# Transformer block with three attention branches and a convolutional gated FFN

A Trainium2 kernel in raw Bass, and a series of changes to it. Each change is traced through the code, then its result is given.

The kernel normalises 512 tokens of width 1024, runs three attention branches (NSA, DIFF, FOX) with gated merging, then a gated feed-forward network with a three-tap convolution, and adds the residual `hid`. Weight blocks stream from DRAM through three ring slots; scalar copies each `raw` block into `wh`, and vector writes the remainder into `wl` over the same bytes as `raw`. Tensor multiplies each pair of split operands given to `passes` in three matmuls, accumulating in eight PSUM banks that scalar and vector empty. The buffers sit at hand-chosen SBUF offsets and many overlap, so semaphores order their reuse: `psum_full` and `psum_free` count results per bank, while `hi_ready` counts quarters of weight blocks and `lo_ready` and `down_used` count whole ones.

## The inputs

The reference program's inputs, by name, type and shape:

~~~text
x: float32 [1, 512, 1024]
attn_norm_g: float32 [1, 1024]
w_in: float32 [1, 1024, 7456]
nsa_q_g: float32 [1, 64]
nsa_k_g: float32 [1, 3, 64]
cmp_pe: float32 [1, 2, 32, 64]
cmp_w1: float32 [1, 2, 2048, 128]
cmp_w2: float32 [1, 2, 128, 64]
diff_q_g: float32 [1, 64]
diff_k_g: float32 [1, 64]
diff_lam: float32 [1, 4, 64]
diff_subln_g: float32 [1, 128]
fox_q_g: float32 [1, 64]
fox_k_g: float32 [1, 64]
fox_b: float32 [1, 8]
w_br: float32 [1, 3, 512, 1024]
w_o: float32 [1, 1024, 1024]
ffn_norm_g: float32 [1, 1024]
w_up: float32 [1, 1024, 5632]
conv_w: float32 [1, 3, 2816]
conv_b: float32 [1, 2816]
w_down: float32 [1, 2816, 1024]
~~~

## The kernel

This version passes the check below. Parts that the changes do not touch are left out, as marked.

~~~python
import concourse.bass as bass
from concourse import mybir
from contextlib import ExitStack
P = 128
S = 512
D = 1024
HD = 64
TT = S // P
KD = D // P
D_FF = 2816
NF = D_FF // P
NCMP = 31
EPS = 1e-6
LAM_INIT = 0.2
BLOCK = 2048
RING = 3
C_ATTN, C_FFN = 0, 8
C_CONVW = 16
C_CONVB = C_CONVW + 3 * NF
C_SUBLN = C_CONVB + NF
C_QG = C_SUBLN + 1
C_KG = C_QG + 3
C_PE = C_KG + 5
C_LAM = C_PE + 32
C_FOXB = C_LAM + 4 * HD
C_END = C_FOXB + 8
K_ID, K_D, K_W, K_M, K_DC, K_SEL, K_VALID, K_U = 0, 128, 640, 1152, 1280, 1408, 2432, 2433
K_END = 3329
NSA, DIFF, FOX = 0, 1, 2
PROJ = {NSA: ["cmp", "small", "nq0", "nq1", "slc", "win"],
        DIFF: ["dq0", "dq1", "dk0", "dk1", "dv0", "dv1"],
        FOX: ["fq0", "fq1", "fk0", "fk1", "fv0", "fv1"]}
BLOCKS = [(NSA, PROJ[NSA][0])]
# ... lines 34 to 38 left out
BI = {n: i for i, n in enumerate(BLOCKS)}
B_UP = len(BLOCKS)
N_UP = D_FF // 256
B_DOWN = B_UP + 2 * N_UP
N_DOWN = NF // 2
N_BLOCKS = B_DOWN + N_DOWN
assert B_UP % 2 == 0
LN_EXP = "natural_log_exp_and_others"
SLOPES8 = [2.0 ** -(h + 1) for h in range(8)]
def units_of(m):
    if m == NSA:
        return [(k, h, 0, i) for i in range(TT) for h in range(8) for k in ("slc", "win")]
    if m == DIFF:
        return [("diff", h, c, i) for i in range(TT) for h in range(4) for c in range(2)]
    return [("fox", h, 0, i) for i in range(TT) for h in range(8)]
def span(u):
    kind, h, c, i = u
    s0 = max(0, i - 2) * P if kind == "win" else 0
    return s0, (i + 1) * P - s0
GATE_STEPS = KD * 3
FILL = KD * GATE_STEPS
HEAD_FILL = {NSA: 24, DIFF: 4, FOX: 4}
def has_pv(m, q):
    return m != DIFF or q % 2 == 1
def pv_index(m, q):
    return q // 2 if m == DIFF else q
def attention_events(m):
    U = len(units_of(m))
# ... lines 67 to 69 left out
    def put(j, *event):
        at.setdefault(j, []).append(event)
# ... lines 72 to 77 left out
    def put_fill(j, f0, f1):
        put(j, "G", f0, f1)
        for f in range(f0, f1):
            if (f + 1) % (2 * GATE_STEPS) == 0:
                b = BI[(m, "gate0")] + f // (2 * GATE_STEPS) + 2
                for piece in range(4):
                    if m < FOX or b < BI[(m, "gate3")] + 2:
                        put(j + 1 + piece, "W", b, piece)
                        put(j + 2 + piece, "WL", b, piece)
# ... lines 87 to 125 left out
def build(nc, x, wblk, w1, w2, params, consts, out):
    f32, f32r = mybir.dt.float32, mybir.dt.float32r
    ACT, ALU, AX = mybir.ActivationFunctionType, mybir.AluOpType, mybir.AxisListType
    KB = 1024
    place, results = {}, [0] * 8
    def plan(key, bank):
        place[key] = (bank, results[bank])
        results[bank] += 1
    turn = 0
    def plan_t(key):
        nonlocal turn
        plan(key, 4 + turn % 2)
        turn += 1
    T_CHUNKS = {n: [0, 1] for n in ("nq0", "nq1", "slc", "win", "dq0", "dq1", "dk0", "dk1", "fq0", "fq1", "fk0", "fk1")}
    EVENTS = {m: attention_events(m) for m in (NSA, DIFF, FOX)}
    def plan_p(m, name):
        for half in range(1 if name == "small" else 2):
            plan(("P", m, name, half), 6 + half if name == "nq0" else (BI[(m, name)] % 2) * 2 + half)
    for k in range(KD):
        plan(("N", 0, k), k)
    for m in (NSA, DIFF, FOX):
# ... lines 147 to 162 left out
        for e in EVENTS[m]:
# ... lines 164 to 174 left out
            elif e[0] == "O":
                plan(("O", m, e[1]), 2 + pv_index(m, e[1]) % 2)
            elif e[0] == "SC":
                plan(("SC", e[1]), 7)
            elif e[0] == "TC":
                plan_t(("TC", e[1]))
            elif e[0] == "OC":
                plan(("OC", e[1], 0), 2)
                plan(("OC", e[1], 1), 3)
            elif e[0] == "OT":
                plan_t(("OT", m, e[1]))
            elif e[0] == "P":
                name = PROJ[m + 1][0]
                if e[2] == 0:
                    plan(("P", m + 1, name, e[1]), (BI[(m + 1, name)] % 2) * 2 + e[1])
        for c in range(KD):
            plan(("B", m, c), (2, 3, 6, 7, 4, 5, 0, 1)[c])
    for n in range(4):
        for half in range(2):
            plan(("WO", n, half), (n % 2) * 2 + half)
        for k in range(2 * n - 2, 2 * n):
            if k >= 0:
                plan(("N", 1, k), 4 + k % 2)
    plan(("N", 1, 6), 4)
    plan(("N", 1, 7), 5)
    plan(("R",), 6)
    up0 = list(results)
    for b in range(4):
        results[b] += N_UP
    for d in range(KD):
        plan(("Y", d), d)
    for d in range(KD):
        plan(("YT", d), d)
    with ExitStack() as ctx:
        base = -(-nc.sbuf_base // 64) * 64
        used = [0]
        def at(name, shape, dt, off):
            size = 4
            for s in shape[1:]:
                size *= s
            used[0] = max(used[0], off + size)
            return nc.alloc_sbuf_tensor_at(name, shape, dt, offset=base + off)
        aT_h = at("aT_h", [P, KD, S], f32r, 0)
        aT_l = at("aT_l", [P, KD, S], f32r, 16 * KB)
        raw = [at(f"raw{i}", [P, BLOCK], f32, (32 + 8 * i) * KB) for i in range(RING)]
        wl = [at(f"wl{i}", [P, BLOCK], f32r, (32 + 8 * i) * KB) for i in range(RING)]
        wh = [at(f"wh{i}", [P, BLOCK], f32r, (32 + 8 * (RING + i)) * KB) for i in range(2)]
        RX = (32 + 8 * (RING + 2)) * KB
        x0 = at("x0", [P, TT, D], f32, RX)
        nrm = [at(f"nrm{i}", [P, TT, 256], f32, RX + 4 * KB * i) for i in range(2)]
        prob = at("prob", [P, 6, S], f32, RX)
        probT = at("probT", [P, 2, S], f32, RX + 12 * KB)
        bt = at("bt", [P, 2, S], f32, RX + 12 * KB)
        hid = at("hid", [P, TT, D], f32, RX)
        RA = RX + 16 * KB
        stage = at("stage", [P, K_U], f32, RA)
# ... lines 231 to 238 left out
        V = at("V", [P, TT, S], f32, RA + 48 * KB)
# ... lines 240 to 244 left out
        RM = RA + 72 * KB
# ... lines 246 to 256 left out
        sq = at("sq", [P, 2, S], f32, RA + 88 * KB)
        RC = RA + 92 * KB
        slopeI = at("slopeI", [P, 8, P], f32r, RC)
        distD = at("distD", [P, S], f32r, RC + 4 * KB)
        distW = at("distW", [P, S], f32r, RC + 6 * KB)
        causal = at("causal", [P, P], f32r, RC + 8 * KB)
        sel = at("sel", [P, 8, P], f32r, RC + 9 * KB)
        later = at("later", [P, 896], f32, RC + 13 * KB)
        otok = at("otok", [P, 2, S], f32, RC + 13 * KB)
        fT = at("fT", [P, S], f32r, RC + 17 * KB)
        rstdT = at("rstdT", [P, S], f32, RC + 16 * KB)
        ones = at("ones", [P, P], f32, RC + 18 * KB)
        diag = at("diag", [P, TT, P], f32, RA + 82 * KB)
        actT_h = at("actT_h", [P, NF, S], f32r, RA)
        actT_l = at("actT_l", [P, NF, S], f32r, RA + 44 * KB)
        uc = at("uc", [P, 2, S], f32, RA + 88 * KB)
        gl = at("gl", [P, 2, S], f32, RA + 92 * KB)
        av = at("av", [P, 2, S], f32, RA + 96 * KB)
        yT = at("yT", [P, KD, S], f32, 0)
        outt = at("outt", [P, TT, D], f32, 32 * KB)
        RK = RC + 19 * KB
        ident = at("ident", [P, P], f32, RK)
        identr = at("identr", [P, P], f32r, RK + 512)
        par = at("par", [P, C_END], f32, RK + KB)
        RS = RK + KB + -(-4 * C_END // 32) * 32
        so = [RS]
        def small(name, shape, dt=f32):
            t = at(name, shape, dt, so[0])
            n = 4
            for s in shape[1:]:
                n *= s
            so[0] += -(-n // 32) * 32
            return t
        ss = small("ss", [P, TT])
        xss = small("xss", [P, TT, 2])
        sst = small("sst", [P, TT, 4])
        lnv = small("lnv", [P, 16])
        rstd = small("rstd", [P, 16])
# ... lines 295 to 317 left out
        ps = [ctx.enter_context(nc.psum_tensor(f"ps{i}", [P, S], f32)) for i in range(8)]
        def sem(name):
            return ctx.enter_context(nc.semaphore(name))
# ... lines 321 to 360 left out
        def free(eng, key):
            b, r = place[key]
            eng.wait_ge(psum_free[b], r + 1)
        def full(eng, key):
            b, r = place[key]
            eng.wait_ge(psum_full[b], r + 1)
# ... lines 367 to 376 left out
        def used(eng, b):
            if b < B_UP:
                full(eng, last_result[b])
            elif b < B_DOWN:
                i, half = divmod(b - B_UP, 2)
                eng.wait_ge(psum_full[2 * half + 1], up0[2 * half + 1] + i + 1)
            else:
                eng.wait_ge(down_used, b - B_DOWN + 1)
        def bank(key):
            return ps[place[key][0]]
        hi_order = [("N", 0, k) for k in range(KD)]
# ... lines 388 to 396 left out
        QK_CHUNK = {"nq0": 0, "nq1": 2, "slc": 4, "win": 6, "dq0": 0, "dq1": 2, "dk0": 4, "dk1": 6,
                    "fq0": 0, "fq1": 2, "fk0": 4, "fk1": 6}
        GAIN = {"nq0": C_QG, "nq1": C_QG, "slc": C_KG + 1, "win": C_KG + 2, "dq0": C_QG + 1, "dq1": C_QG + 1,
                "dk0": C_KG + 3, "dk1": C_KG + 3, "fq0": C_QG + 2, "fq1": C_QG + 2, "fk0": C_KG + 4, "fk1": C_KG + 4}
        NORM_JOBS = [(m, n) for m in (NSA, DIFF, FOX) for n in PROJ[m] if n in T_CHUNKS]
        NORMS = [n for m, n in NORM_JOBS]
# ... lines 403 to 405 left out
        def operands(m, u):
            kind, h, c, i = u
            if kind in ("slc", "win"):
                kc = (0 if kind == "slc" else 2) + h // 4
                return h, kc
            if kind == "diff":
                h = 2 * h + c
            return h, h
        def unit_no(m, j):
            return sum(len(units_of(q)) for q in range(m)) + j
        def v_cols(u):
            kind, h, c, i = u
            if kind == "slc":
                return h // 4 * 64, 64
            if kind == "win":
                return 128 + h // 4 * 64, 64
            if kind == "diff":
                return h * P, P
            return h * 64, 64
        block = ctx.enter_context(nc.Block())
        @block.sync
        def _(sp):
            xv = x[0].rearrange("(t p) d -> t p d", p=P)
            for t in range(TT):
                sp.dma_start(x0[:, t, :], xv[t]).then_inc(x_in[t], 16)
            sp.dma_start(ident[:, :], consts[:, K_ID:K_ID + P]).then_inc(id_in, 16)
            def load(b, cols=BLOCK):
                if b >= RING:
                    used(sp, b - RING)
                sp.dma_start(raw[b % RING][:, 0:cols], wblk[b, :, 0:cols]).then_inc(raw_in[b % RING], 16)
            load(0)
            sp.dma_start(par[:, :], params).then_inc(par_in, 16)
            load(1, KD * 32)
            sp.dma_start(stage[:, :], consts[:, 0:K_U]).then_inc(const_in, 16)
            sp.dma_start(later[:, :], consts[:, K_U:K_U + 896]).then_inc(const_in, 16)
            load(2)
            load(3)
            sp.dma_start(w1_sb[:, :, :, :], w1).then_inc(cw_in, 16)
            sp.dma_start(w2_sb[:, :, :], w2).then_inc(cw_in, 16)
            for b in range(4, BI[("wo", 2)]):
                load(b)
            sp.wait_ge(merged_ready, 2 * KD)
            sp.dma_start(hid[:, :, :], x[0].rearrange("(t p) d -> p t d", p=P)).then_inc(h_in, 16)
            for b in range(BI[("wo", 2)], N_BLOCKS):
                load(b)
            outv = out[0].rearrange("(t p) d -> p t d", p=P)
            for n in range(4):
                sp.wait_ge(out_ready, 2 * n + 2)
                sp.dma_start(outv[:, :, n * 256:(n + 1) * 256], outt[:, :, n * 256:(n + 1) * 256]).then_inc(out_done, 16)
            sp.wait_ge(out_done, 64)
        @block.scalar
        def _(act):
            links = [0]
            def link(ins):
                links[0] += 1
                ins.then_inc(act_link, 1)
                act.wait_ge(act_link, links[0])
            def split(b, piece=None):
                if b >= 2 and piece in (None, 0):
                    used(act, b - 2)
                if piece in (None, 0):
                    act.wait_ge(raw_in[b % RING], (b // RING + 1) * 16)
                if piece is None:
                    n = KD * 32 if b == BI[(NSA, "small")] else BLOCK
                    nc.scalar.activation(wh[b % 2][:, 0:n], raw[b % RING][:, 0:n], ACT.Copy).then_inc(hi_ready, 4)
                    return
                cols = slice(piece * 512, piece * 512 + 512)
                nc.scalar.activation(wh[b % 2][:, cols], raw[b % RING][:, cols], ACT.Copy).then_inc(hi_ready, 1)
            def take_hi(key, dst, src, scale):
                full(act, key)
                nc.scalar.activation(dst, src, ACT.Copy, scale=scale).then_inc(hi_taken, 1)
            def inv_rms(dst, src, width):
                rows, n = src.shape[0], src.shape[1]
                link(nc.scalar.activation(lnv[0:rows, 0:n], src, ACT.Ln, scale=1.0 / width, bias=epsc[0:rows, :]))
                nc.scalar.activation(dst, lnv[0:rows, 0:n], ACT.Exp, scale=-0.5).then_inc(rstd_ready, 1)
            def post(m, name):
                if name in T_CHUNKS:
# ... lines 483 to 494 left out
                elif name in ("dv0", "dv1", "fv0", "fv1"):
                    vc = 256 * int(name[2])
                    for half in range(2):
                        full(act, ("P", m, name, half))
                        b = place[("P", m, name, half)][0]
                        nc.scalar.activation(V[:, 2 * half:2 * half + 2, vc:vc + 256],
                                             ps[b][:, :].rearrange("p (t c) -> p t c", t=2), ACT.Copy).then_inc(psum_free[b], 1)
            def post_t(m, name):
                if name == "small":
# ... lines 504 to 530 left out
            def compression(name):
# ... lines 532 to 542 left out
                elif name == "nq1":
                    full(act, ("KC",))
                    nc.scalar.activation(ksq[:, :], bank(("KC",))[0:HD, 0:HD], ACT.Square).then_inc(ksq_ready, 1)
                    act.wait_ge(kss_ready, 1)
                    inv_rms(rstd[0:HD, 0:1], kss[:, :], HD)
                elif name == "slc":
                    take_hi(("KCT",), kc_hh[:, :, :], bank(("KCT",))[:, 0:64].rearrange("p (g n) -> p g n", g=2), par[:, C_KG:C_KG + 1])
                    full(act, ("F",))
                    nc.scalar.activation(fT[0:8, :], bank(("F",))[0:8, :], ACT.Copy, scale=-1.0).then_inc(hi_taken, 1)
            nc.scalar.preload_act_table_set(LN_EXP)
            act.wait_ge(eps_set, 1)
# ... lines 554 to 565 left out
            for m in (NSA, DIFF, FOX):
# ... lines 567 to 580 left out
                for e in EVENTS[m]:
# ... lines 582 to 590 left out
                    elif what == "A" and pv_index(m, j) % 2 == 1:
                        s0, n = span(units[j])
                        b = place[("A", m, j)][0]
                        full(act, ("A", m, j))
                        nc.scalar.activation(probT[:, 1, 0:n], ps[b][:, 0:n], ACT.Copy).then_inc(psum_free[b], 1)
                    elif what == "G":
                        for f in range(e[1], e[2]):
# ... lines 598 to 609 left out
                    elif what == "TC":
                        b = place[("TC", j)][0]
                        full(act, ("TC", j))
                        nc.scalar.activation(pcT[:, :, :], ps[b][:, 0:256].rearrange("p (e t) -> p e t", e=2),
                                             ACT.Copy).then_inc(psum_free[b], 1)
                    elif what == "SUB":
                        last = len(units) // TT * (j + 1) - 1
# ... lines 617 to 631 left out
                for c in range(KD):
                    if m == FOX:
                        act.wait_ge(merged_ready, KD + c + 1)
                        nc.scalar.activation(mT_h[:, c, :], merged[:, c, :], ACT.Copy, scale=0.5).then_inc(merged_hi, 1)
                    if c % 4 == 3:
                        split(BI[(m, f"br{c // 4}")] + 2)
            def squares(n):
                for t in range(TT):
                    nc.scalar.activation(sq[:, 0, 0:256], hid[:, t, n * 256:(n + 1) * 256], ACT.Square,
                                         accum_out=sst[:, t, n:n + 1]).then_inc(sst_ready, 1)
                    act.wait_ge(sst_ready, TT * n + t + 1)
            def ffn_hi(k):
                take_hi(("N", 1, k), aT_h[:, k, :], bank(("N", 1, k))[:, :], par[:, C_FFN + k:C_FFN + k + 1])
            nc.scalar.preload_act_table_set(LN_EXP)
            for n in range(4):
# ... lines 647 to 654 left out
            ffn_hi(7)
            squares(3)
            act.wait_ge(sums_ready, 1)
            inv_rms(rstd[:, 0:TT], ss[:, :], D)
            split(BI[("wo", 3)] + 2)
            nc.scalar.preload_act_table(ACT.Gelu_apprx_tanh)
            for i in range(N_UP):
                for c in range(2):
                    act.wait_ge(conv_done, 2 * i + (c + 1))
                    nc.scalar.activation(gl[:, c, :], uc[:, c, :], ACT.Gelu_apprx_tanh).then_inc(gelu_ready, 1)
                    if c == 0:
                        split(B_UP + 2 * i + 2)
                for c in range(2):
                    act.wait_ge(psum_free[2 + c], i + (up0[2 + c] + 1))
                    nc.scalar.activation(actT_h[:, 2 * i + c, :], av[:, c, :], ACT.Copy).then_inc(act_hi, 1)
                split(B_UP + 2 * i + 3)
            for n in range(2, N_DOWN):
                split(B_DOWN + n)
            for d in range(0, KD, 2):
                full(act, ("Y", d))
                b = place[("Y", d)][0]
                nc.scalar.activation(yT[:, d, :], ps[b][:, :], ACT.Copy).then_inc(psum_free[b], 1)
        @block.vector
        def _(dve):
            links = [0]
            def link(ins):
                links[0] += 1
                ins.then_inc(dve_link, 1)
                dve.wait_ge(dve_link, links[0])
            def split(b, piece=None):
                dve.wait_ge(hi_ready, 4 * b + (4 if piece is None else piece + 1))
                if piece is None:
                    cols = slice(0, KD * 32 if b == BI[(NSA, "small")] else BLOCK)
                else:
                    cols = slice(piece * 512, piece * 512 + 512)
                ins = nc.vector.tensor_tensor(wl[b % RING][:, cols], raw[b % RING][:, cols], wh[b % 2][:, cols].bitcast(f32), ALU.subtract)
                if piece in (None, 3):
                    ins.then_inc(lo_ready, 1)
                elif b == 0:
                    ins.then_inc(first_lo, 1)
            def take_lo(key, dst, hi, src, scale):
                dve.wait_ge(hi_taken, hi_at[key])
                b = place[key][0]
                nc.vector.scalar_tensor_tensor(dst, src, scale, hi.bitcast(f32), ALU.mult, ALU.subtract).then_inc(psum_free[b], 1)
            def post(m, name):
                if name in T_CHUNKS:
# ... lines 701 to 704 left out
                    for half in range(2):
                        dve.wait_ge(sq_ready, 2 * q + half + 1)
                        nc.vector.tensor_reduce(hss[:, 2 * half:2 * half + 2, 0:nh],
                                                sq[:, half, 0:2 * w].rearrange("p (t h c) -> p t h c", t=2, c=HD),
                                                AX.X, ALU.add).then_inc(hss_ready, 1)
                    if q >= 2:
                        full(dve, ("T", *NORM_JOBS[q - 2], 1))
# ... lines 712 to 749 left out
            def post_t(m, name):
                if name == "small":
# ... lines 752 to 756 left out
                    fb = par[:, C_FOXB:C_FOXB + 8].unsqueeze(1).to_broadcast([P, TT, 8])
                    nc.vector.tensor_tensor(logf[:, :, :], smallt[:, :, 24:32], fb, ALU.add).then_inc(small_v, 1)
                    lv = par[:, C_LAM:C_LAM + 4 * HD].rearrange("p (a b c) -> p a b c", a=2, b=2)
                    nc.vector.tensor_tensor(lprod[:, :, :], lv[:, :, 0, :], lv[:, :, 1, :], ALU.mult).then_inc(small_v, 1)
                    dve.wait_ge(small_v, 2)
                    nc.vector.tensor_reduce(lamt[:, :], lprod[:, :, :], AX.X, ALU.add).then_inc(small_v, 1)
                    dve.wait_ge(small_a, 1)
                    link(nc.vector.tensor_scalar(gsm[:, :, :], gsm[:, :, :], 1.0, None, ALU.add))
# ... lines 765 to 790 left out
            def compression(name):
                if name == "nq1":
                    dve.wait_ge(ksq_ready, 1)
                    nc.vector.tensor_reduce(kss[:, :], ksq[:, :], AX.X, ALU.add).then_inc(kss_ready, 1)
                    link(nc.vector.memset(vblk[:, :, :], 0.0))
                    full(dve, ("VC",))
# ... lines 797 to 817 left out
            for t in range(TT):
# ... lines 819 to 821 left out
                dve.wait_ge(xsq_ready, 2 * t + 2)
                nc.vector.tensor_tensor(ss[:, t:t + 1], xss[:, t, 0:1], xss[:, t, 1:2], ALU.add).then_inc(x_sums, 1)
                dve.wait_ge(rstd_ready, t + 1)
                nc.vector.tensor_scalar(xn0[:, t, :], x0[:, t, :], rstd[:, t:t + 1], None, ALU.mult).then_inc(xn_ready, 1)
# ... lines 826 to 833 left out
            for m in (NSA, DIFF, FOX):
# ... lines 835 to 846 left out
                for e in EVENTS[m]:
# ... lines 848 to 853 left out
                    if what == "S":
                        full(dve, ("S", m, j))
                        nc.vector.tensor_reduce(nmx[:, j:j + 1], bank(("S", m, j))[:, 0:n], AX.X, ALU.max, negate=True).then_inc(max_ready, 1)
                    elif what == "C":
                        free(dve, ("S", m, j))
                        if m == DIFF:
# ... lines 860 to 863 left out
                            link(nc.vector.tensor_scalar(dst, prob[:, (j - 1) % 4, 0:n], rl[:, j - 1:j], None, ALU.mult))
                            nc.vector.scalar_tensor_tensor(dst, prob[:, j % 4, 0:n], coef[:, j:j + 1], dst, ALU.mult, ALU.add).then_inc(comb_ready, 1)
                        else:
                            link(nc.vector.reciprocal(rl[:, j:j + 1], lsum[:, j:j + 1]))
# ... lines 868 to 874 left out
                    elif what == "O":
# ... lines 876 to 878 left out
                        if m == NSA:
                            free(dve, ("OC", i, h % 2) if kind == "slc" else ("O", m, j - 1))
                            nc.vector.scalar_tensor_tensor(dst, ps[b][:, 0:HD], coef[:, j:j + 1], dst, ALU.mult, ALU.add).then_inc(psum_free[b], 1)
                        elif m == DIFF:
                            nc.vector.tensor_copy(otok[:, i % 2, h * P:(h + 1) * P], ps[b][:, 0:P]).then_inc(psum_free[b], 1)
# ... lines 884 to 910 left out
                    elif what == "SUB":
                        dve.wait_ge(sub_sq, j + 1)
                        nc.vector.tensor_reduce(hss[:, j, :], sq[:, 0, :].rearrange("p (h c) -> p h c", c=P), AX.X, ALU.add).then_inc(sub_sums, 1)
                    elif what == "SUN":
                        dve.wait_ge(rstd_ready, rs_at[("SUB", j)])
# ... lines 916 to 926 left out
                def merged_part(c):
                    dve.wait_ge(merged_hi, c + 1)
                    nc.vector.scalar_tensor_tensor(mT_l[:, c, :], merged[:, c, :], 0.5, mT_h[:, c, :].bitcast(f32), ALU.mult,
                                                   ALU.subtract).then_inc(merged_lo, 1)
                for c in range(KD):
# ... lines 932 to 935 left out
                    if m > NSA and c >= 2:
                        dve.wait_ge(merged_ready, (m - 1) * KD + c - 1)
                    nc.vector.scalar_tensor_tensor(dst, gate[:, c, :], 1.0, ps[pb][:, :], ALU.add, ALU.mult).then_inc(psum_free[pb], 1)
                    if m == FOX and c > 0:
                        merged_part(c - 1)
# ... lines 941 to 944 left out
            def ffn_lo(k):
                take_lo(("N", 1, k), aT_l[:, k, :], aT_h[:, k, :], bank(("N", 1, k))[:, :], par[:, C_FFN + k:C_FFN + k + 1])
            nc.vector.memset(ones[:, :], 1.0).then_inc(diag_ready, 1)
            dve.wait_ge(h_in, 16)
            for n in range(4):
                for half in range(2):
                    full(dve, ("WO", n, half))
                    b = place[("WO", n, half)][0]
                    dst = hid[:, 2 * half:2 * half + 2, n * 256:(n + 1) * 256]
                    nc.vector.tensor_tensor(dst, ps[b][:, :].rearrange("p (t c) -> p t c", t=2), dst, ALU.add).then_inc(psum_free[b], 1)
                for k in range(max(0, 2 * n - 2), 2 * n):
                    ffn_lo(k)
# ... lines 957 to 960 left out
            dve.wait_ge(sst_ready, 4 * TT)
            nc.vector.tensor_reduce(ss[:, :], sst[:, :, :], AX.X, ALU.add).then_inc(sums_ready, 1)
            dve.wait_ge(rstd_ready, rs_at[("N", 1)])
            for t in range(TT):
                nc.vector.tensor_scalar(diag[:, t, :], ident[:, :], rstd[:, t:t + 1], None, ALU.mult).then_inc(diag_ready, 1)
            split(BI[("wo", 3)] + 2)
            full(dve, ("R",))
            nc.vector.tensor_copy(rstdT[:, :], bank(("R",))[:, :]).then_inc(psum_free[6], 1)
            free(dve, ("R",))
            for i in range(N_UP):
                for c in range(2):
# ... lines 972 to 974 left out
                    def tap(j):
                        n = 6 * i + (C_CONVW + 3 * c + j)
                        return par[:, n:n + 1]
                    nc.vector.tensor_scalar(uc[:, c, :], un[:, c, :], tap(2), par[:, 2 * i + (C_CONVB + c):2 * i + (C_CONVB + c) + 1],
                                            ALU.mult, ALU.add).then_inc(conv_step, 1)
                    dve.wait_ge(conv_step, 4 * i + (2 * c + 1))
                    nc.vector.scalar_tensor_tensor(uc[:, c, 1:S], un[:, c, 0:S - 1], tap(1), uc[:, c, 1:S], ALU.mult,
                                                   ALU.add).then_inc(conv_step, 1)
                    dve.wait_ge(conv_step, 4 * i + (2 * c + 2))
                    nc.vector.scalar_tensor_tensor(uc[:, c, 2:S], un[:, c, 0:S - 2], tap(0), uc[:, c, 2:S], ALU.mult,
                                                   ALU.add).then_inc(conv_done, 1)
                dve.wait_ge(conv_done, 2 * i + 2)
                split(B_UP + 2 * i + 2)
                for c in range(2):
                    dve.wait_ge(psum_full[2 + c], i + (up0[2 + c] + 1))
                    dve.wait_ge(glr_ready, 2 * i + (c + 1))
                    nc.vector.tensor_tensor(av[:, c, :], gl[:, c, :], ps[2 + c][:, :], ALU.mult).then_inc(psum_free[2 + c], 1)
                for c in range(2):
                    dve.wait_ge(act_hi, 2 * i + (c + 1))
                    nc.vector.tensor_tensor(actT_l[:, 2 * i + c, :], av[:, c, :], actT_h[:, 2 * i + c, :].bitcast(f32),
                                            ALU.subtract).then_inc(act_lo, 1)
                split(B_UP + 2 * i + 3)
            for n in range(2, N_DOWN):
                split(B_DOWN + n)
            def finish(d):
                full(dve, ("YT", d))
                cols = slice(d * P, (d + 1) * P)
                nc.vector.tensor_tensor(outt[:, :, cols], bank(("YT", d))[:, :].rearrange("p (t c) -> p t c", t=TT), hid[:, :, cols],
                                        ALU.add).then_inc(out_ready, 1)
            for d in range(KD):
                if d % 2 == 1:
                    full(dve, ("Y", d))
                    b = place[("Y", d)][0]
                    nc.vector.tensor_copy(yT[:, d, :], ps[b][:, :]).then_inc(psum_free[b], 1)
                if d >= 2:
                    finish(d - 2)
            finish(KD - 2)
            finish(KD - 1)
        @block.gpsimd
        def _(pool):
            pool.wait_ge(const_in, 32)
            pool.wait_ge(psum_full[7], 1)
            nc.gpsimd.tensor_copy(valid[:, :], stage[:, K_VALID:K_VALID + 1])
            nc.gpsimd.tensor_copy(identr[:, :], stage[:, K_ID:K_ID + P])
            nc.gpsimd.tensor_copy(distD[:, :], stage[:, K_D:K_D + S])
            nc.gpsimd.tensor_copy(distW[:, :], stage[:, K_W:K_W + S])
            nc.gpsimd.tensor_copy(causal[:, :], stage[:, K_M:K_M + P])
            for h in range(8):
                nc.gpsimd.tensor_scalar(biasC[:, :, h, :], stage[:, K_DC:K_DC + P].rearrange("p (t n) -> p t n", t=TT), SLOPES8[h], None, ALU.mult)
            nc.gpsimd.memset(kc_l[:, :, :, :].bitcast(f32), 0.0)
            nc.gpsimd.tensor_copy(sel[:, :, :].rearrange("p h n -> p (h n)"), stage[:, K_SEL:K_SEL + 1024])
            nc.gpsimd.memset(fT[:, :].bitcast(f32), 0.0)
            for h in range(8):
                ins = nc.gpsimd.tensor_scalar(slopeI[:, h, :], stage[:, K_ID:K_ID + P], SLOPES8[h], None, ALU.mult)
            ins.then_inc(const_ready, 1)
            for m in (DIFF, FOX):
                for c in range(KD):
                    free(pool, ("B", m, c))
                    free(pool, ("B", NSA, c))
                    if m == FOX:
                        pool.wait_ge(merged_ready, c + 1)
                    nc.gpsimd.tensor_tensor(merged[:, c, :], merged[:, c, :], bt[:, c % 2, :], ALU.add).then_inc(merged_ready, 1)
            pool.wait_ge(psum_free[6], place[("R",)][1] + 1)
            for i in range(N_UP):
                for c in range(2):
                    pool.wait_ge(gelu_ready, 2 * i + (c + 1))
                    nc.gpsimd.tensor_tensor(gl[:, c, :], gl[:, c, :], rstdT[:, :], ALU.mult).then_inc(glr_ready, 1)
        @block.tensor
        def _(pe):
            def begin(key):
                b, r = place[key]
                if r:
                    pe.wait_ge(psum_free[b], r)
                return ps[b]
            def done(key, ins):
                ins.then_inc(psum_full[place[key][0]], 1)
            def passes(dst, a_h, a_l, b_h, b_l, start, stop):
                nc.tensor.matmul(dst, a_h, b_h, start=start, stop=False)
                nc.tensor.matmul(dst, a_h, b_l, start=False, stop=False)
                return nc.tensor.matmul(dst, a_l, b_h, start=False, stop=stop)
            def weights(b, k, cols):
                pe.wait_ge(lo_ready, b + 1)
                return [w[:, 0:k * cols].rearrange("p (k c) -> p k c", k=k) for w in (wh[b % 2], wl[b % RING])]
            def project(b, keys, tiles=(0, 1)):
                h, l = weights(b, KD, 256)
                for key in keys:
                    half = key[3]
                    bk = begin(key) if 0 in tiles else bank(key)
                    for t in tiles:
                        rows = slice((2 * half + t) * P, (2 * half + t + 1) * P)
                        for k in range(KD):
                            ins = passes(bk[:, t * 256:(t + 1) * 256], aT_h[:, k, rows], aT_l[:, k, rows], h[:, k], l[:, k],
                                         k == 0, k == KD - 1)
                    if 1 in tiles:
                        done(key, ins)
            def transposes(key, blocks):
                bk = begin(key)
                for n, src in enumerate(blocks):
                    ins = nc.tensor.transpose(bk[:, n * P:(n + 1) * P], src, ident[:, :])
                done(key, ins)
# ... lines 1075 to 1264 left out
            def ffn_transposes(k):
                free(pe, ("WO", k // 2, 0))
                free(pe, ("WO", k // 2, 1))
                transposes(("N", 1, k), [hid[:, t, k * P:(k + 1) * P] for t in range(TT)])
            for n in range(4):
# ... lines 1270 to 1282 left out
                for k in range(max(0, 2 * n - 2), 2 * n):
                    ffn_transposes(k)
            def up_chunk(i, b, c, ks=range(KD), first=False):
                blk = B_UP + 2 * i + b
                h, l = [w[:, :].rearrange("p (k c) -> p k c", k=KD) for w in (wh[blk % 2], wl[blk % RING])]
                bk = 2 * b + c
                if ks[0] == 0:
                    pe.wait_ge(psum_free[bk], i + up0[bk])
                cols = slice(c * P, (c + 1) * P)
                for k in ks:
                    if first:
                        free(pe, ("N", 1, k))
                    ins = passes(ps[bk][:, :], h[:, k, cols], l[:, k, cols], aT_h[:, k], aT_l[:, k], k == 0, k == KD - 1)
                if ks[-1] == KD - 1:
                    ins.then_inc(psum_full[bk], 1)
            pe.wait_ge(lo_ready, B_UP + 1)
            up_chunk(0, 0, 0, range(6), first=True)
            ffn_transposes(6)
            ffn_transposes(7)
            up_chunk(0, 0, 1, range(6))
            up_chunk(0, 0, 0, (6, 7), first=True)
            up_chunk(0, 0, 1, (6, 7))
            pe.wait_ge(diag_ready, TT + 1)
            bk = begin(("R",))
            for t in range(TT):
                ins = nc.tensor.matmul(bk[:, t * P:(t + 1) * P], ones[:, :], diag[:, t, :], start=True, stop=True)
            done(("R",), ins)
            pe.wait_ge(lo_ready, B_UP + 2)
            for c in range(2):
                up_chunk(0, 1, c)
            for i in range(1, N_UP):
                for b in range(2):
                    pe.wait_ge(lo_ready, 2 * i + (B_UP + b + 1))
                    for c in range(2):
                        up_chunk(i, b, c)
            def finish(d):
                free(pe, ("Y", d))
                transposes(("YT", d), [yT[:, d, t * P:(t + 1) * P] for t in range(TT)])
            def down(n):
                first, last = n == 0, n == N_DOWN - 1
                blk = B_DOWN + n
                pe.wait_ge(lo_ready, n + (B_DOWN + 1))
                pe.wait_ge(act_lo, 2 * n + 2)
                h, l = [w[:, :].rearrange("p (k c) -> p k c", k=2) for w in (wh[blk % 2], wl[blk % RING])]
                acts = [[t[:, 2 * n + k, :] for t in (actT_h, actT_l)] for k in range(2)]
                for d in range(KD):
                    if first:
                        begin(("Y", d))
                    cols = slice(d * P, (d + 1) * P)
                    for k in range(2):
                        ins = passes(ps[d][:, :], h[:, k, cols], l[:, k, cols], acts[k][0], acts[k][1], first and k == 0, last and k == 1)
                    if last:
                        done(("Y", d), ins)
                        if d >= 2:
                            finish(d - 2)
                if not last:
                    ins.then_inc(down_used, 1)
            for n in range(N_DOWN):
                down(n)
            finish(KD - 2)
            finish(KD - 1)
def pack_params(np, a):
    def cols(v):
        return v.reshape(-1, P).T
    def twice(v):
        return np.concatenate([v, v])[:, None]
    conv = a["conv_w"][0].reshape(3, NF, P).transpose(2, 1, 0).reshape(P, 3 * NF)
    pe = [a["cmp_pe"][0, i].reshape(16, P).T for i in range(2)]
    rows = [np.broadcast_to(v.reshape(1, -1), (P, v.size)) for v in (a["diff_lam"][0], a["fox_b"][0])]
    gains = [a["nsa_q_g"][0], a["diff_q_g"][0], a["fox_q_g"][0], a["nsa_k_g"][0, 0], a["nsa_k_g"][0, 1], a["nsa_k_g"][0, 2],
             a["diff_k_g"][0], a["fox_k_g"][0]]
    parts = [cols(a["attn_norm_g"][0]), cols(a["ffn_norm_g"][0]), conv, cols(a["conv_b"][0]), cols(a["diff_subln_g"][0])]
    out = np.concatenate(parts + [twice(g) for g in gains] + pe + rows, axis=1)
    assert out.shape == (P, C_END)
    return np.ascontiguousarray(out)
def pack_constants(np):
    far = -1e30
    c = np.zeros((P, K_END), np.float32)
    p = np.arange(P)[:, None]
# ... lines 1362 to 1380 left out
    def rows_of(w, k):
        return w.reshape(k, P, -1).transpose(1, 0, 2).reshape(P, -1)
# ... lines 1383 to 1404 left out
def kernel(**inputs):
# ... lines 1406 to 1418 left out
    args = [nc.dram_tensor(n, v.shape, mybir.dt.from_np(v.dtype), kind="ExternalInput").ap() for n, v in arrays.items()]
    args.append(nc.dram_tensor("out", (1, S, D), mybir.dt.float32, kind="ExternalOutput").ap())
# ... lines 1421 to 1424 left out
~~~

## The check

Each version is built for the chip and then run in the instruction-level simulator with its race detector on. The run must end, and the outputs must be finite and agree with the reference within bounds. A version can fail by a data race (a PSUM bank conflict among them), a semaphore race, a deadlock, NaN or inf, wrong values, a read of memory that it has not written, or a refusal by the build. The simulator fills memory that was never written with NaN and refuses most reads of bytes that still belong to an earlier tile.

## Change 1, to the kernel above

~~~diff
--- before.py
+++ after.py
@@ -203,8 +203,6 @@
         results[b] += N_UP
     for d in range(KD):
         plan(("Y", d), d)
-    for d in range(KD):
-        plan(("YT", d), d)
     with ExitStack() as ctx:
         base = -(-nc.sbuf_base // 64) * 64
         used = [0]
@@ -272,8 +270,7 @@
         uc = at("uc", [P, 2, S], f32, RA + 88 * KB)
         gl = at("gl", [P, 2, S], f32, RA + 92 * KB)
         av = at("av", [P, 2, S], f32, RA + 96 * KB)
-        yT = at("yT", [P, KD, S], f32, 0)
-        outt = at("outt", [P, TT, D], f32, 32 * KB)
+        outt = at("outt", [P, TT, D], f32, 0)
         RK = RC + 19 * KB
         ident = at("ident", [P, P], f32, RK)
         identr = at("identr", [P, P], f32r, RK + 512)
@@ -449,10 +446,11 @@
             for b in range(BI[("wo", 2)], N_BLOCKS):
                 load(b)
             outv = out[0].rearrange("(t p) d -> p t d", p=P)
-            for n in range(4):
-                sp.wait_ge(out_ready, 2 * n + 2)
-                sp.dma_start(outv[:, :, n * 256:(n + 1) * 256], outt[:, :, n * 256:(n + 1) * 256]).then_inc(out_done, 16)
-            sp.wait_ge(out_done, 64)
+            for d in range(KD):
+                t, cols = d // 2, slice(d % 2 * S, d % 2 * S + S)
+                sp.wait_ge(out_ready, d + 1)
+                sp.dma_start(outv[:, t, cols], outt[:, t, cols]).then_inc(out_done, 16)
+            sp.wait_ge(out_done, 16 * KD)
         @block.scalar
         def _(act):
             links = [0]
@@ -670,10 +668,6 @@
                 split(B_UP + 2 * i + 3)
             for n in range(2, N_DOWN):
                 split(B_DOWN + n)
-            for d in range(0, KD, 2):
-                full(act, ("Y", d))
-                b = place[("Y", d)][0]
-                nc.scalar.activation(yT[:, d, :], ps[b][:, :], ACT.Copy).then_inc(psum_free[b], 1)
         @block.vector
         def _(dve):
             links = [0]
@@ -996,20 +990,10 @@
                 split(B_UP + 2 * i + 3)
             for n in range(2, N_DOWN):
                 split(B_DOWN + n)
-            def finish(d):
-                full(dve, ("YT", d))
-                cols = slice(d * P, (d + 1) * P)
-                nc.vector.tensor_tensor(outt[:, :, cols], bank(("YT", d))[:, :].rearrange("p (t c) -> p t c", t=TT), hid[:, :, cols],
-                                        ALU.add).then_inc(out_ready, 1)
             for d in range(KD):
-                if d % 2 == 1:
-                    full(dve, ("Y", d))
-                    b = place[("Y", d)][0]
-                    nc.vector.tensor_copy(yT[:, d, :], ps[b][:, :]).then_inc(psum_free[b], 1)
-                if d >= 2:
-                    finish(d - 2)
-            finish(KD - 2)
-            finish(KD - 1)
+                t, cols = d // 2, slice(d % 2 * S, d % 2 * S + S)
+                full(dve, ("Y", d))
+                nc.vector.tensor_tensor(outt[:, t, cols], bank(("Y", d))[:, :], hid[:, t, cols], ALU.add).then_inc(out_ready, 1)
         @block.gpsimd
         def _(pool):
             pool.wait_ge(const_in, 32)
@@ -1315,9 +1299,6 @@
                     pe.wait_ge(lo_ready, 2 * i + (B_UP + b + 1))
                     for c in range(2):
                         up_chunk(i, b, c)
-            def finish(d):
-                free(pe, ("Y", d))
-                transposes(("YT", d), [yT[:, d, t * P:(t + 1) * P] for t in range(TT)])
             def down(n):
                 first, last = n == 0, n == N_DOWN - 1
                 blk = B_DOWN + n
@@ -1328,19 +1309,17 @@
                 for d in range(KD):
                     if first:
                         begin(("Y", d))
-                    cols = slice(d * P, (d + 1) * P)
+                    rows, cols = slice(d // 2 * P, d // 2 * P + P), slice(d % 2 * S, d % 2 * S + S)
                     for k in range(2):
-                        ins = passes(ps[d][:, :], h[:, k, cols], l[:, k, cols], acts[k][0], acts[k][1], first and k == 0, last and k == 1)
+                        f = 2 * n + k
+                        ins = passes(ps[d][:, :], actT_h[:, f, rows], actT_l[:, f, rows], h[:, k, cols], l[:, k, cols],
+                                     first and k == 0, last and k == 1)
                     if last:
                         done(("Y", d), ins)
-                        if d >= 2:
-                            finish(d - 2)
                 if not last:
                     ins.then_inc(down_used, 1)
             for n in range(N_DOWN):
                 down(n)
-            finish(KD - 2)
-            finish(KD - 1)
 def pack_params(np, a):
     def cols(v):
         return v.reshape(-1, P).T
~~~

The change computes the down projection token-major, with actT_h and actT_l stationary and the weight block moving, drops the final transposes and yT, moves outt to offset 0, and stores outt by half rows. Two things are to be checked: whether each passes call gives ps[d] the token rows and columns that outt[:, t, cols] expects, and whether every access to aT_h has ended before outt is written over it.

In `down`, `actT_h[:, f, rows]` holds 128 features by the 128 tokens of tile `d // 2`, and `h[:, k, cols]` holds the same features by 512 of 1024 output columns, chosen by `d % 2`. With the first operand stationary, `ps[d]` becomes tokens by columns. The vector loop derives `t` and `cols` from the same `d // 2` and `d % 2` for `hid` and `outt`. Start is set only at `n` 0, `k` 0, so 22 chunks sum in one bank per `d`. The layout agrees.

`outt` takes 4 × 1024 × 4 bytes, 16 KB at offset 0, exactly `aT_h`. Its last readers are the `up_chunk` matmuls, all issued before `down(0)`; the vector reads in `take_lo` precede `free(pe, ("N", 1, k))`. The Trainium skill's page "TensorE: Matmul & The Clock Gate" states that matmuls complete in program order. `done(("Y", d), ins)` sits on bank `d`'s last matmul, so `full(dve, ("Y", d))` follows every read.

Stores wait for `out_ready` of `d + 1`, and eight increments of 16 meet `16 * KD`.

Verdict: it passes the check.

Result: the version passed the check.

## Change 2, on top of change 1

This one passes the check and is taken as given; later changes start from it.

~~~diff
--- before.py
+++ after.py
@@ -1305,7 +1305,6 @@
                 pe.wait_ge(lo_ready, n + (B_DOWN + 1))
                 pe.wait_ge(act_lo, 2 * n + 2)
                 h, l = [w[:, :].rearrange("p (k c) -> p k c", k=2) for w in (wh[blk % 2], wl[blk % RING])]
-                acts = [[t[:, 2 * n + k, :] for t in (actT_h, actT_l)] for k in range(2)]
                 for d in range(KD):
                     if first:
                         begin(("Y", d))
~~~

## Change 3, on top of change 2

~~~diff
--- before.py
+++ after.py
@@ -270,7 +270,7 @@
         uc = at("uc", [P, 2, S], f32, RA + 88 * KB)
         gl = at("gl", [P, 2, S], f32, RA + 92 * KB)
         av = at("av", [P, 2, S], f32, RA + 96 * KB)
-        outt = at("outt", [P, TT, D], f32, 0)
+        outt = at("outt", [P, TT, D], f32, 32 * KB)
         RK = RC + 19 * KB
         ident = at("ident", [P, P], f32, RK)
         identr = at("identr", [P, P], f32r, RK + 512)
~~~

The change moves outt from offset 0 to offset 32 KB, where the raw and wl ring begins, and leaves its shape and users alone. Two things are to be checked: whether scalar and vector splits of earlier blocks have finished with the raw and wl bytes that outt covers, and whether each vector write to outt lands only on wl bytes that the last down block no longer needs.

`raw[i]` and `wl[i]` share 8 KB at 32 + 8i KB, so the 16 KB of `outt` cover slots 0 and 1. A vector split waits on `hi_ready`, which scalar raises after reading `raw`, and the split of each block raises `lo_ready` once, at its end. `down(10)` waits for `n + (B_DOWN + 1)`, which counts every block, before the matmuls whose `psum_full` vector awaits. No split is outstanding.

The printed names give 18 projections, 12 gates, 6 `br` and 4 `wo` blocks, so `B_UP` is 40, `B_DOWN` 62 and the last block 72, in slot 0. There `cols` depends on `d % 2`, so `wl[0][:, 0:512]` is read with `k` 0 at `d` 0, 2, 4 and 6.

The `d` 0 write, `outt[:, 0, 0:512]`, occupies 32 to 34 KB, those same bytes. `full(dve, ("Y", 0))` covers only the matmuls through `d` 0. Tensor continues without waiting for vector, and at `d` 2 `nc.tensor.matmul(dst, a_h, b_l, start=False, stop=False)` reads the bytes. Nothing orders that read before the write.

Verdict: it fails with a data race.

Result: the version failed with a data race.

~~~text
RaceCondition: Single-core race (core 0)
WRITE(outt_109) without proper synchronization with prior op READ(wl0_54) which is PE instruction #5705, but this WRITE is only synchronized with PE instructions through #5697.
Prior Instruction I-11029 :  PE Matmult out=[dt.float32@ps2_set:[[512, 128], [1, 512]]] in=[dt.float32r@wl0_54_set:[[2048, 128], [1, 512]], dt.float32r@actT_h_104_set+10368:[[11264, 128], [1, 128]]] start_tensor_calc=False stop_tensor_calc=False tile_size=(128, 128) tile_position=(0, 0) 
Current Instruction I-3813 : DVE TensorTensor wait:S[psum_full0]>=39 out=[dt.float32@outt_109_set:[[4096, 128], [1, 512]]] in=[dt.float32@ps0_set:[[512, 128], [1, 512]], dt.float32@hid_65_set:[[4096, 128], [1, 512]]] op=AluOpType.add  update:S[out_ready]++1
~~~

## Change 4, on top of change 2

~~~diff
--- before.py
+++ after.py
@@ -270,7 +270,8 @@
         uc = at("uc", [P, 2, S], f32, RA + 88 * KB)
         gl = at("gl", [P, 2, S], f32, RA + 92 * KB)
         av = at("av", [P, 2, S], f32, RA + 96 * KB)
-        outt = at("outt", [P, TT, D], f32, 0)
+        yT = at("yT", [P, KD, S], f32, 0)
+        outt = at("outt", [P, TT, D], f32, 32 * KB)
         RK = RC + 19 * KB
         ident = at("ident", [P, P], f32, RK)
         identr = at("identr", [P, P], f32r, RK + 512)
~~~

The change declares a buffer yT at offset 0 and moves outt from offset 0 to 32 KB, over the raw and wl ring. Two things are to be checked: whether each write to outt after a full on ("Y", d) touches only wl bytes that down has finished reading, and whether declaring yT over aT_h leaves every access to aT_h and aT_l unaffected.

The bytes of `outt` now start at 32 KB, where `wl[0]` starts, and its `d` 0 half row is `wl[0][:, 0:512]`. The blocks named in the code are 18 projections, 12 gates, 6 `br` and 4 `wo`, making `B_UP` 40; 22 up and 11 down blocks follow, so the last is 72 and 72 % 3 is slot 0.

In `down(10)` the column half is `d % 2`. Tensor therefore reads `wl[0][:, 0:512]` at `k` 0 for token tile 0 at `d` 0, then again for tile 1 at `d` 2. `done(("Y", 0), ins)` raises `psum_full[0]` after the six matmuls of `d` 0, which is the last thing that vector awaits before its first `outt` write. Inside the `d` loop of `down(10)` no line makes tensor wait for vector, and the first write does not wait for `d` 2, so the write and the later `b_l` read are unordered.

`yT` spans 8 × 512 × 4 bytes, 16 KB at offset 0, over `aT_h` only. No engine's code names it, so accesses to `aT_h` and `aT_l` are unaffected. The `wl[0]` conflict remains: low weight parts can be overwritten with output values while still needed.

Verdict: it fails with a data race.

Result: the version failed with a data race.

~~~text
RaceCondition: Single-core race (core 0)
WRITE(outt_110) without proper synchronization with prior op READ(wl0_54) which is PE instruction #5705, but this WRITE is only synchronized with PE instructions through #5697.
Prior Instruction I-11030 :  PE Matmult out=[dt.float32@ps2_set:[[512, 128], [1, 512]]] in=[dt.float32r@wl0_54_set:[[2048, 128], [1, 512]], dt.float32r@actT_h_104_set+10368:[[11264, 128], [1, 128]]] start_tensor_calc=False stop_tensor_calc=False tile_size=(128, 128) tile_position=(0, 0) 
Current Instruction I-3814 : DVE TensorTensor wait:S[psum_full0]>=39 out=[dt.float32@outt_110_set:[[4096, 128], [1, 512]]] in=[dt.float32@ps0_set:[[512, 128], [1, 512]], dt.float32@hid_65_set:[[4096, 128], [1, 512]]] op=AluOpType.add  update:S[out_ready]++1
~~~
